# A change to a kernel

A Trainium2 kernel in raw Bass. Each change is traced through the code before it is run; then its result is given, and at the end why.

## The inputs

From the reference program:

~~~python
D_MODEL = 1024
BATCH = 1
SEQ = 512
DEPTH = 1
DEC_BATCH = 8
DEC_SEQ = 8
PAST_LEN = 1024
PAGE_SIZE = 128
N_HEADS = 16
N_KV_HEADS = 2
HEAD_DIM = 64
GROUP = N_HEADS // N_KV_HEADS
WINDOW = 128
ATTN_BLOCK = WINDOW
Q_W = N_HEADS * HEAD_DIM
KV_W = N_KV_HEADS * HEAD_DIM
CONV_DIM = D_MODEL
CONV_WIDTH = 3
IN_SPLITS = (
    Q_W,
    Q_W + KV_W,
    Q_W + 2 * KV_W,
    Q_W + 2 * KV_W + CONV_DIM,
    Q_W + 2 * KV_W + 2 * CONV_DIM,
    Q_W + 2 * KV_W + 3 * CONV_DIM,
    Q_W + 2 * KV_W + 3 * CONV_DIM + D_MODEL,
)
IN_COLS = Q_W + 2 * KV_W + 3 * CONV_DIM + 2 * D_MODEL
N_EXPERTS = 64
TOP_K = 6
N_GROUPS = 8
TOPK_GROUPS = 4
EXPERT_FF = 256
SHARED_FF = 256
ROUTED_SCALE = 2.5
MOE_BLOCK = 128
PLE_DIM = 256
LN_EPS = 1e-5
DN_ALPHA = (2 * DEPTH) ** 0.25
DN_BETA = (8 * DEPTH) ** -0.25
kernel_name = "hybrid_swa_sink_shortconv_moe_deepnorm_step"
~~~

The reference program's inputs, by name, type and shape:

~~~text
x_prompt: float32 [1, 512, 1024]
x_sample: float32 [8, 8, 1024]
p_prompt: float32 [1, 1, 512, 256]
p_sample: float32 [1, 8, 8, 256]
state_win_k: float32 [1, 8, 128, 2, 64]
state_win_v: float32 [1, 8, 128, 2, 64]
state_conv: float32 [1, 8, 2, 1024]
w_in: float32 [1, 1024, 6400]
attn_sinks: float32 [1, 16]
conv_w: float32 [1, 3, 1024]
w_attn_out: float32 [1, 1024, 1024]
w_conv_out: float32 [1, 1024, 1024]
w_o: float32 [1, 1024, 1024]
ln1_g: float32 [1, 1024]
ln1_b: float32 [1, 1024]
w_router: float32 [1, 1024, 64]
router_bias: float32 [1, 64]
w_e_gate: float32 [1, 64, 1024, 256]
w_e_up: float32 [1, 64, 1024, 256]
w_e_down: float32 [1, 64, 256, 1024]
w_s_gate: float32 [1, 1024, 256]
w_s_up: float32 [1, 1024, 256]
w_s_down: float32 [1, 256, 1024]
w_ple_gate: float32 [1, 1024, 1024]
w_ple_proj: float32 [1, 256, 1024]
ln2_g: float32 [1, 1024]
ln2_b: float32 [1, 1024]
~~~

## The kernel

This version passes the check below. Parts that the changes do not touch are left out, as marked.

~~~python
from contextlib import ExitStack
import numpy as np
import concourse.bass as bass
from concourse import mybir
F32 = mybir.dt.float32
F32R = mybir.dt.float32r
BF16 = mybir.dt.bfloat16
I32 = mybir.dt.int32
U32 = mybir.dt.uint32
ALU = mybir.AluOpType
ACT = mybir.ActivationFunctionType
AX = mybir.AxisListType
P = 128
D = 1024
KC = D // P
SEQ, NB_S, S_S = 512, 8, 8
NS = NB_S * S_S
T = SEQ + NS
HALF = T // 2
NT = (T + P - 1) // P
N_HEADS, N_KV, HD = 16, 2, 64
NPAIR_H = N_HEADS // N_KV
WIN = 128
NBLK = SEQ // WIN
KEYS_S = WIN + NS
Q_W, KV_W = N_HEADS * HD, N_KV * HD
PLE = 256
NE, TOPK, NGRP, TOPG = 64, 6, 8, 4
FF = 256
ROUTED_SCALE = 2.5
ALPHA = 2 ** 0.25
LN_EPS = 1e-5
NPE = NE // 2
SLOT = 64
MAXPASS = NPE + T * TOPK // SLOT + 2
BIG = 1e30
PAD_V = 5000.0
COL_K, COL_CB = Q_W, Q_W + 2 * KV_W
COL_CC, COL_CH = COL_CB + D, COL_CB + 2 * D
COL_GA, COL_GC = COL_CB + 3 * D, COL_CB + 4 * D
GW = 256
G_Q, G_GA, G_AO, G_C, G_GC, G_WO, G_PP, G_SG, G_SU, G_PG, G_SD = 1, 5, 9, 13, 25, 33, 37, 38, 39, 40, 44
N_GROUPS_W = 45
def pack_constants():
    neg = -BIG
    ident = np.eye(P, dtype=np.float32)
    q, k = np.arange(P)[:, None] + P, np.arange(2 * P)[None]
    band = (q - k >= 0) & (q - k < WIN)
    first = band & (k >= P)
# ... lines 50 to 61 left out
    iota64 = np.tile(np.arange(64, dtype=np.float32), (P, 1))
    iota128 = np.tile(np.arange(128, dtype=np.float32), (P, 1))
    iota_pass = np.tile(np.arange(MAXPASS, dtype=np.float32), (P, 1))
    side = np.tile((np.arange(NE) % 2 * SLOT).astype(np.float32), (P, 1))
# ... lines 66 to 73 left out
    def __init__(self, base, it=0, per=0):
        self.base = base
        self.v = base + it * per
        self.par = base % 2
        self.half = base // 2 + it * (per // 2)
def decoder_step(nc, x_prompt, x_sample, p_prompt, p_sample, win_k, win_v, conv_state, w_in, sinks,
# ... lines 80 to 83 left out
    with ctx:
        base0 = (nc.sbuf_base + 31) // 32 * 32
        def at(name, shape, dt, off):
            return nc.alloc_sbuf_tensor_at(name, shape, dt, offset=base0 + off)
        def sem(name):
            return ctx.enter_context(nc.semaphore(name))
        o_a, o_c, o_ring = 0, 36864, 73728
# ... lines 91 to 131 left out
        small = [o_h + 22528]
        def sm(name, shape, dt):
            size = {F32: 4, I32: 4, U32: 4, F32R: 4, BF16: 2}[dt] * int(np.prod(shape[1:]))
            t = at(name, shape, dt, small[0])
            small[0] += (size + 31) // 32 * 32
            return t
        ident = sm("ident", [P, P], F32)
# ... lines 139 to 149 left out
        ds = sm("ds", [P, 2, 2], F32)
# ... lines 151 to 161 left out
        tabx = sm("tabx", [P, MAXPASS], U32)
        taby = sm("taby", [P, MAXPASS], U32)
        n_pass = sm("n_pass", [1, NPE], I32)
        cum_pass = sm("cum_pass", [1, NPE], I32)
        stats = at("stats", [P, NT, 4, 6], F32, o_stats)
        proj = ctx.enter_context(nc.psum_tensor("proj", [P, 4, 512], F32))
        att = ctx.enter_context(nc.psum_tensor("att", [P, 4, 512], F32))
        def slot(i):
            return proj[:, 2 * i:2 * i + 2, 0:HALF]
# ... lines 171 to 215 left out
        NTK = NT * TOPK
        hot = at("hot", [P, NTK, NE], F32, 181248)
        picked = at("picked", [P, NTK, NE], F32, 188928)
        tab_a = at("tab_a", [P, TOPK, P], F32, 196608)
        tab_b = at("tab_b", [P, TOPK, MAXPASS], F32, 199680)
        rt = [201792]
        rt_small = [o_a + 30208]
        def rsm(name, shape, dt, pool=rt):
            size = {F32: 4, I32: 4, U32: 4, BF16: 2}[dt] * int(np.prod(shape[1:]))
            t = at(name, shape, dt, pool[0])
            pool[0] += (size + 31) // 32 * 32
            return t
# ... lines 228 to 241 left out
        ebest = rsm("ebest", [P, NT, 8], F32, rt_small)
        eidx = rsm("eidx", [P, NT, 8], U32, rt_small)
        eidx_f = rsm("eidx_f", [P, NT, TOPK], F32, rt_small)
        xg = at("xg", [P, D], F32, 172032)
        xt = at("xt", [P, KC, P], F32, 176128)
        ysb = at("ysb", [P, D], F32, 180224)
        sg = at("sg", [P, FF], F32, 184320)
        g_e = at("g_e", [P, FF], F32, 185344)
        h_e = at("h_e", [P, FF], F32, 186368)
        ht_e = at("ht_e", [P, 2, P], F32, 187392)
        w_exp = [at(f"w_exp{i}", [P, 2, 3 * KC * FF], F32, o) for i, o in enumerate((o_c, o_b))]
        y_buf = [at(f"y_buf{i}", [P, TOPK, D], F32, o) for i, o in enumerate((86016, o_b))]
        g2b2 = at("g2b2", [P, 2, D], F32, 110592)
# ... lines 255 to 257 left out
        nmax = rsm("nmax", [P, NPE], F32)
        npass_i = rsm("npass_i", [P, NPE], I32)
        npass_f = rsm("npass_f", [P, NPE], F32, rt_small)
        cums = [at(f"cums{i}", [P, NPE], F32, o_a + 30208 + 128 * i) for i in range(2)]
        assert rt[0] <= 208640 and rt_small[0] <= o_a + 34816, (rt[0], rt_small[0] - o_a)
        slot_j, col_j = (at(n, [P, NTK], F32, o_a + 34816 + 128 * i)
                                 for i, n in enumerate(("slot_j", "col_j")))
        ssum = at("ssum", [P, NT], F32, o_a + 34816 + 384)
        tab_f = at("tab_f", [P, MAXPASS], F32, o_a + 34816 + 416)
        tab_e = at("tab_e", [P, MAXPASS], F32, o_a + 34816 + 768)
        tab_i = at("tab_i", [P, MAXPASS], I32, o_a + 34816 + 1120)
        tab_s = at("tab_s", [P, MAXPASS], I32, o_a + 34816 + 1472)
        gidx_col = at("gidx_col", [P, 1], U32, o_a + 34816 + 1824)
        sidx_col = at("sidx_col", [P, 1], U32, o_a + 34816 + 1856)
        x2_d = nc.dram_tensor("x2_rows", [T, D], F32)
        y_d = nc.dram_tensor("expert_rows", [T * TOPK, D], F32)
        def tile_bank(t):
            return proj[:, t, :] if t < 4 else att[:, 0, :]
        def pg_bank(t):
            return proj[:, 2 + t, :] if t < 2 else att[:, t - 2, :]
        ld_p, ld_res, ld_rt, ld_ln1, ld_ln2 = (sem(n) for n in ("ld_p", "ld_res", "ld_rt", "ld_ln1", "ld_ln2"))
# ... lines 279 to 286 left out
        pg_ready, pg_read = sem("pg_ready"), sem("pg_read")
        tb_ready, tb_used, routed, res_done = (sem(n) for n in ("tb_ready", "tb_used", "routed", "res_done"))
        sd_ready, sd_read = sem("sd_ready"), sem("sd_read")
        x_zero, gathered, scattered = sem("x_zero"), sem("gathered"), sem("scattered")
        wx = [sem(f"wx{i}") for i in range(2)]
        xtr, xt_a, xt_d = sem("xtr"), sem("xt_a"), sem("xt_d")
        gu_ready, sg_ready, h_ready, htr, ht_ready = (sem(n) for n in ("gu_ready", "sg_ready", "h_ready", "htr", "ht_ready"))
        y_mm, y_a, y_dv = sem("y_mm"), sem("y_a"), sem("y_dv")
# ... lines 295 to 299 left out
        QUADS = [(t, c) for t in range(NT) for c in range(2)]
        CHUNKS_AT = [2, 2, 2, 2, 1, 1, 2, 2, 1, 1]
        def ntok(t):
            return P if t < NT - 1 else NS
        def two(ap):
            return ap.rearrange("p (a n) -> p a n", a=2)
        def row(t, m):
            return t[:, bass.ds(m, 1), :].rearrange("p o n -> p (o n)")
        def halves(g):
            for i in range(2):
                raw, hi, lo = (t[:, g.par, :].rearrange("p (c x n) -> p c x n", c=KC, x=4) for t in (w_raw, w_hi, w_lo))
                yield raw[:, :, i:4:2, :], hi[:, :, 2 * i:2 * i + 2, :], lo[:, :, 2 * i:2 * i + 2, :]
        def split_hi(act, g, used=None, count=None):
            act.wait_ge(w_dma[g.par], (g.half + 1) * 32)
            if used is not None:
                act.wait_ge(used, count)
            elif g.base >= 2:
                act.wait_ge(mm_ready[1], g.v - 1)
            if G_Q <= g.base < G_GA:
                for raw, hi, _ in halves(g):
                    last = nc.scalar.activation(hi, raw, ACT.Copy)
                last.then_inc(hi_done, 1)
            else:
                nc.scalar.activation(w_hi[:, g.par, :], w_raw[:, g.par, :], ACT.Copy).then_inc(hi_done, 1)
        def split_lo(dve, g):
            dve.wait_ge(hi_done, g.v + 1)
            if G_Q <= g.base < G_GA:
                for raw, hi, lo in halves(g):
                    last = nc.vector.tensor_tensor(lo, raw, hi.bitcast(F32), ALU.subtract)
                last.then_inc(w_ready, 1)
            else:
                nc.vector.tensor_tensor(w_lo[:, g.par, :], w_raw[:, g.par, :], w_hi[:, g.par, :].bitcast(F32),
                                        ALU.subtract).then_inc(w_ready, 1)
        def past(e, i):
            e.sem_inc(passed[i], 1)
        def pass_counts(e, p, prev=None):
            return e.value_load(n_pass[0:1, bass.ds(p, 1)], min_val=1, max_val=T // SLOT)
        def total_passes(e):
            return e.value_load(cum_pass[0:1, NPE - 1:NPE], min_val=NPE, max_val=MAXPASS - 1)
        @block.sync
        def _(sp):
            def load(g, w, c0):
                src = w[0].rearrange("(c p) n -> p c n", p=P)[:, :, bass.ds(c0, GW)]
                if g.base >= 2:
                    sp.wait_ge(w_ready, g.v - 1)
                    if not isinstance(g.v, int):
                        past(nc.sync, 4)
                sp.dma_start(w_raw[:, g.par, :].rearrange("p (c n) -> p c n", c=KC),
                             src).then_inc(w_dma[g.par], 32)
            load(Step(0), w_in, COL_K)
            wq = w_in[0][:, 0:Q_W].rearrange("(c p) (h n) -> p c h n", p=P, h=2)
            for j in range(4):
                g = Step(G_Q + j)
                if j:
                    sp.wait_ge(w_ready, g.v - 1)
                for e in range(2):
                    sp.dma_start(w_raw[:, g.par, :].rearrange("p (c h n) -> p c h n", c=KC, h=2)[:, :, e, :],
# ... lines 357 to 361 left out
            with sp.Fori(0, 2) as it:
                for i in range(2):
                    g = Step(G_AO + i, it, 2)
                    sp.wait_ge(w_ready, g.v - 1)
                    past(nc.sync, 4)
                    for e in range(2):
                        sp.dma_start(w_raw[e * HD:(e + 1) * HD, g.par, :].rearrange("p (c n) -> p c n", c=KC),
                                     wao[e][:, :, bass.ds(it * 2 * GW + i * GW, GW)]).then_inc(w_dma[g.par], 16)
            with sp.Fori(0, 2) as it:
                for i in range(6):
# ... lines 372 to 380 left out
            def load_wide(g, w):
                sp.wait_ge(w_ready, g.v - 1)
                sp.dma_start(w_raw[:, g.par, :].rearrange("p (c n) -> p c n", c=2), wide(w)).then_inc(w_dma[g.par], 32)
            load_wide(Step(G_PP), w_pp)
            load(Step(G_SG), w_sg, 0)
            load(Step(G_SU), w_su, 0)
            for j in range(4):
                load(Step(G_PG + j), w_pg, j * GW)
            load_wide(Step(G_SD), w_sd)
            def load_pair(p, i):
                for e in range(2):
                    for k, (w, c) in enumerate(((w_eg, KC), (w_eu, KC), (w_ed, 2))):
                        src = w[0][bass.ds(p * 2 + e, 1)].rearrange("o (p c) n -> p (o c n)", c=c)
                        sp.dma_start(w_exp[i][:, e, k * KC * FF:(k + 1) * KC * FF], src).then_inc(wx[i], 16)
            sp.wait_ge(pg_ready, 4 * NT + 1)
            sp.wait_ge(w_ready, N_GROUPS_W)
            load_pair(0, 0)
            sp.wait_ge(res_done, 1)
            sp.wait_ge(routed, 1)
            load_pair(1, 1)
            with sp.Fori(0, NPE // 2 - 1) as it:
                for i in range(2):
                    done = sp.value_load(cum_pass[0:1, bass.ds(it * 2 + i, 1)], min_val=1, max_val=MAXPASS - 1)
                    sp.wait_ge(y_mm, done)
                    past(nc.sync, 4)
                    load_pair(it * 2 + (2 + i), i)
            k_all = total_passes(sp)
            sp.wait_ge(scattered, k_all * 16 + 16)
            past(nc.sync, 4)
            for t in range(NT):
                w = ntok(t)
                if t >= 2:
                    sp.wait_ge(y_used, t - 1)
                sp.dma_start(y_buf[t % 2][0:w, :, :], y_d[t * P * TOPK:(t * P + w) * TOPK, :]
                             .rearrange("(p j) n -> p j n", j=TOPK)).then_inc(ld_y[t % 2], 16)
            for t in range(NT):
                w = ntok(t)
                sp.wait_ge(y_done, t + 1)
                dst = y_prompt[0, t * P:(t + 1) * P] if t < NT - 1 else y_sample.rearrange("b s n -> (b s) n")
                sp.dma_start(dst, res[0:w, t, :]).then_inc(y_out, 16)
            sp.wait_ge(y_out, NT * 16)
        @block.gpsimd
        def _(pool):
            nc.gpsimd.memset(k_t[:, 0:WIN], 0.0).then_inc(zeroed, 1)
            nc.gpsimd.memset(v_tok[:, 0, :], 0.0).then_inc(zeroed, 1)
            pool.wait_ge(kv_tok_ready, 1)
            pool.dma_start(nk_p[0, 0].rearrange("w g d -> w (g d)"), k_tok[:, 0, :]).then_inc(st_out, 16)
            pool.dma_start(nv_p[0, 0].rearrange("w g d -> w (g d)"), v_tok[:, NT - 1, :]).then_inc(st_out, 16)
            for b in range(NB_S):
                pool.dma_start(nk_s[0, b, WIN - S_S:WIN].rearrange("w g d -> w (g d)"),
                               k_tok[b * S_S:(b + 1) * S_S, 1, :]).then_inc(st_out, 16)
                pool.dma_start(nv_s[0, b, WIN - S_S:WIN].rearrange("w g d -> w (g d)"),
                               v_tok[b * S_S:(b + 1) * S_S, NT, :]).then_inc(st_out, 16)
            pool.wait_ge(cn_out, 1)
            pool.dma_start(nconv_p[0, 0], cn_tok[0:2, :]).then_inc(st_out, 16)
            pool.dma_start(nconv_s[0].rearrange("b j n -> (b j) n"), cn_tok[2:18, :]).then_inc(st_out, 16)
            for g in range(G_SG, N_GROUPS_W):
                pool.wait_ge(w_ready, g)
                pool.wait_ge(hi_done, g + 1)
                nc.gpsimd.tensor_tensor(w_lo[:, g % 2, :], w_raw[:, g % 2, :], w_hi[:, g % 2, :].bitcast(F32),
                                        ALU.subtract).then_inc(w_ready, 1)
            pool.wait_ge(sd_ready, 2 * NT)
            pool.dma_start(g2b2[:, 0, :], ln2_g[0].partition_broadcast(P)).then_inc(scattered, 16)
            nc.gpsimd.memset(xg[:, :], 0.0).then_inc(x_zero, 1)
            pool.wait_ge(routed, 1)
            pool.wait_ge(x2_out, 16 * NT)
            pool.wait_ge(x_zero, 1)
            def gather(k):
                nc.gpsimd.tensor_copy(gidx_col[:, :], tabx[:, bass.ds(k, 1)])
                pool.drain()
                pool.indirect_dma_start(out=xg[:, :], out_offset=None, in_=x2_d[:, :],
                                        in_offset=bass.IndirectOffsetOnAxis(ap=gidx_col[:, 0:1], axis=0),
                                        bounds_check=T - 1, oob_is_err=False).then_inc(gathered, 16)
            gather(0)
            k_all = total_passes(pool)
            with pool.Fori(0, k_all) as k:
                pool.wait_ge(xtr, k + 1)
                past(nc.gpsimd, 3)
                gather(k + 1)
                pool.wait_ge(y_a, k + 2)
                pool.wait_ge(y_dv, k + 2)
                past(nc.gpsimd, 3)
                nc.gpsimd.tensor_copy(sidx_col[:, :], taby[:, bass.ds(k, 1)])
                pool.drain()
                pool.indirect_dma_start(out=y_d[:, :], out_offset=bass.IndirectOffsetOnAxis(ap=sidx_col[:, 0:1], axis=0),
                                        in_=ysb[:, :], in_offset=None, bounds_check=T * TOPK - 1,
                                        oob_is_err=False).then_inc(scattered, 16)
            pool.wait_ge(scattered, k_all * 16 + 16)
            past(nc.gpsimd, 3)
            pool.wait_ge(gathered, k_all * 16 + 16)
            past(nc.gpsimd, 3)
            pool.wait_ge(st_out, (2 + 2 * NB_S + 2) * 16)
            pool.wait_ge(win_out, 32)
        @block.scalar
        def _(act):
            act.dma_start(ident[:, :], const1[:, 0:P]).then_inc(ld_x, 16)
            act.dma_start(x_tok[:, 0:NT - 1, :], xp).then_inc(ld_x, 16)
            act.dma_start(x_tok[0:NS, NT - 1, :], xs).then_inc(ld_x, 16)
# ... lines 479 to 483 left out
            act.dma_start(sel16[:, :], const1[:, C1_W - 16:C1_W]).then_inc(ld_sink, 16)
            act.dma_start(sink16[:, :], sinks[0].partition_broadcast(P)).then_inc(ld_sink, 16)
            act.dma_start(cache_k[:, :, :], win_k[0].rearrange("b w g d -> w b (g d)")).then_inc(ld_ck, 16)
            act.dma_start(cache_v[:, :, :], win_v[0].rearrange("b w g d -> w b (g d)")).then_inc(ld_cv, 16)
# ... lines 488 to 491 left out
            for n, (t, c) in enumerate(QUADS):
                act.wait_ge(tr_x, n + 1)
                w = ntok(t)
                nc.scalar.activation(h_hi[:, 4 * c:4 * c + 4, t * P:t * P + w],
                                     att[:, n % 4, :].rearrange("p (c n) -> p c n", c=4)[:, :, 0:w],
                                     ACT.Copy).then_inc(x_hi, 1)
            split_hi(act, Step(0))
            split_hi(act, Step(1))
            act.wait_ge(mm_ready[0], 1)
            nc.scalar.activation(two(k_t[:, WIN:]), slot(0), ACT.Copy).then_inc(mm_free[0], 1)
            for j in range(4):
                split_hi(act, Step(G_Q + 1 + j))
                act.wait_ge(mm_ready[0], j + 2)
                nc.scalar.activation(two(q_t[:, 2 * j, :]), slot(0), ACT.Copy, scale=HD ** -0.5).then_inc(mm_free[0], 1)
                if j == 0:
                    act.wait_ge(tr_kv, 1)
                    nc.scalar.activation(cache_kt[:, :, :].rearrange("p (a b) n -> p a (b n)", a=2), att[:, 2:4, :],
                                         ACT.Copy).then_inc(ckt_ready, 1)
            act.wait_ge(s_sub, 1)
            nc.scalar.activation(s_s[:, :, :], s_s[:, :, :], ACT.Exp)
# ... lines 512 to 598 left out
            for t in range(NT):
                w = ntok(t)
                act.wait_ge(p_tr, t + 1)
                nc.scalar.activation(pt_hi[:, :, t * P:t * P + w],
                                     att[:, 1 + t % 3, 0:2 * P].rearrange("p (c n) -> p c n", c=2)[:, :, 0:w],
                                     ACT.Copy).then_inc(p_hi, 1)
            act.wait_ge(ld_rt, 48)
            nc.scalar.activation(rw_hi[:, :, :], rw_raw[:, :, :], ACT.Copy).then_inc(rw_h, 1)
            for r0, r1, t0, t1 in ((0, P, 0, NT - 1), (0, NS, NT - 1, NT)):
                act.wait_ge(var_ready, 1)
# ... lines 609 to 611 left out
            for n, (t, c) in enumerate(QUADS):
                w = ntok(t)
                act.wait_ge(pp_ready, n + 1)
                nc.scalar.activation(ppo[0:w, t, c * 512:(c + 1) * 512], proj[0:w, n % 4, :], ACT.Copy).then_inc(pp_read, 1)
            split_hi(act, Step(G_SU), pp_ready, 2 * NT)
            for n, (t, c) in enumerate(QUADS):
                w = ntok(t)
                act.wait_ge(x2_tr, n + 1)
                nc.scalar.activation(xt_hi[:, 4 * c:4 * c + 4, t * P:t * P + w],
                                     att[:, n % 4, :].rearrange("p (c n) -> p c n", c=4)[:, :, 0:w],
                                     ACT.Copy).then_inc(x2_hi, 1)
            for t in range(NT):
                w = ntok(t)
                act.dma_start(x2_d[t * P:t * P + w, :], res[0:w, t, :]).then_inc(x2_out, 16)
            act.wait_ge(rt_ready, 1)
            logits = att[:, 3, 0:NT * NE].rearrange("p (t n) -> p t n", t=NT)
            nc.scalar.activation(scores[:, 0:NT - 1, :], logits[:, 0:NT - 1, :], ACT.Sigmoid)
            nc.scalar.activation(scores[0:NS, NT - 1, :], logits[0:NS, NT - 1, :], ACT.Sigmoid).then_inc(sc_ready, 1)
            for m in range(2):
                act.wait_ge(su_ready, m + 1)
                if m == 0:
                    act.wait_ge(pp_ready, 2 * NT)
                nc.scalar.activation(two(hs_f[:, m, :]), (proj, att)[m][:, 0:2, 0:HALF], ACT.Sigmoid).then_inc(ss_ready, 1)
            split_hi(act, Step(G_PG), su_ready, 2)
            with act.Fori(0, 2) as it:
                for h in range(2):
                    split_hi(act, Step(G_PG + h + 1, it, 2), pg_ready, (it * 2 + h) * NT + 1)
                    for t in range(NT):
# ... lines 640 to 642 left out
                        nc.scalar.activation(sgo[0:w, t, bass.ds((it * 2 + h) * GW, GW)], pg_bank(t)[0:w, 0:GW],
                                             ACT.Sigmoid).then_inc(pg_read, 1)
            act.wait_ge(hs_ready, 2)
            nc.scalar.activation(hs_hi[:, :, :], hs_f[:, :, :], ACT.Copy).then_inc(hs_hd, 1)
            act.wait_ge(sd_ready, 2 * NT)
            act.dma_start(g2b2[:, 1, :], ln2_b[0].partition_broadcast(P)).then_inc(ld_ln2, 16)
            def xt_half(k):
                act.wait_ge(xtr, k + 1)
                nc.scalar.activation(xt[:, 0:4, :].rearrange("p c n -> p (c n)"), proj[:, 0, :], ACT.Copy).then_inc(xt_a, 1)
            xt_half(0)
            act.wait_ge(routed, 1)
            k_all = total_passes(act)
            with act.Fori(0, k_all) as k:
                act.wait_ge(gu_ready, k + 1)
                nc.scalar.activation(sg[:, :], att[:, 0, 0:FF], ACT.Sigmoid).then_inc(sg_ready, 1)
                xt_half(k + 1)
                act.wait_ge(htr, k + 1)
                nc.scalar.activation(ht_e[:, :, :].rearrange("p c n -> p (c n)"), att[:, 1, 0:FF], ACT.Copy).then_inc(ht_ready, 1)
                act.wait_ge(y_mm, k + 1)
                act.wait_ge(scattered, k * 16 + 16)
                nc.scalar.activation(ysb[:, 0:512], proj[:, 2, :], ACT.Copy).then_inc(y_a, 1)
            for t in range(NT):
                w = ntok(t)
                act.wait_ge(var_ready, 2 + t)
                nc.scalar.activation(rstd[0:w, t:t + 1], mv[0:w, t, 1:2], ACT.Sqrt, bias=eps[0:w, :]).then_inc(std_ready, 1)
        @block.tensor
        def _(pe):
# ... lines 670 to 690 left out
            def group(g, src_hi, src_lo):
                for i in range(2):
                    for c in range(KC):
                        chunk(g, i, c, src_hi, src_lo)
# ... lines 695 to 742 left out
                    def pv(mb):
                        pe.wait_ge(pt_read, u0 + 4 * mb + 4 + 1)
                        pe.wait_ge(o_lo, b0 + mb + 1)
                        for c in range(2):
                            for e in range(2):
                                r = slice(e * HD, (e + 1) * HD)
                                last = nc.tensor.matmul(att[r, 3, :], v_blk[h][:, c, r],
                                                        p_t[:, c, e, :, :].rearrange("p m q -> p (m q)"),
                                                        start=(c == 0), stop=(c == 1))
                        last.then_inc(pv_ready, 1)
# ... lines 753 to 816 left out
            def tile_products(g, t, x_hi_, x_lo_, out):
                w = ntok(t)
                whi, wlo = (m[:, g.par, :].rearrange("p (c n) -> p c n", c=KC) for m in (w_hi, w_lo))
                for c in range(KC):
                    for n, (x, v) in enumerate(((x_hi_, whi), (x_hi_, wlo), (x_lo_, whi))):
                        last = nc.tensor.matmul(out, x[:, c, t * P:t * P + w], v[:, c, :],
                                                start=(c == 0 and n == 0), stop=(c == KC - 1 and n == 2))
                return last
            def wide_products(g, t, half, x_hi_, x_lo_, out):
                w = ntok(t)
                whi, wlo = (m[:, g.par, :].rearrange("p (c n) -> p c n", c=2) for m in (w_hi, w_lo))
                for c in range(2):
                    for n, (x, v) in enumerate(((x_hi_, whi), (x_hi_, wlo), (x_lo_, whi))):
                        last = nc.tensor.matmul(out, x[:, c, t * P:t * P + w], v[:, c, half * 512:(half + 1) * 512],
                                                start=(c == 0 and n == 0), stop=(c == 1 and n == 2))
                return last
# ... lines 833 to 913 left out
            def table(it, j, start, stop):
                pe.wait_ge(tb_ready, it * TOPK + j + 1)
                nc.tensor.matmul(att[:, 3, 0:MAXPASS], tab_a[:, j, :], tab_b[:, j, :],
                                 start=start, stop=stop).then_inc(tb_used, 1)
# ... lines 918 to 928 left out
            for n, (t, c) in enumerate(QUADS):
                w = ntok(t)
                if n >= 4:
                    pe.wait_ge(sd_read, n - 3)
                wide_products(Step(G_SD), t, c, hs_hi, hs_lo, proj[0:w, n % 4, :]).then_inc(sd_ready, 1)
            pe.wait_ge(sd_read, 2 * NT)
            def turn(k):
                pe.wait_ge(gathered, k * 16 + 16)
                for c in range(KC):
                    last = nc.tensor.transpose(proj[:, c // 4, c % 4 * P:(c % 4 + 1) * P], xg[:, c:D:KC], ident[:, :])
                last.then_inc(xtr, 1)
            pe.wait_ge(routed, 1)
            turn(0)
            count = pe.alloc_register("pass_count")
            pe.reg_mov(count, 0)
            with pe.Fori(0, NPE // 2) as it:
                for i in range(2):
                    n_of_pair = pass_counts(pe, it * 2 + i)
                    gate_up = [w_exp[i][:, e, 0:2 * KC * FF].rearrange("p (k c n) -> p c k n", k=2, c=KC) for e in range(2)]
                    down = [w_exp[i][:, e, 2 * KC * FF:].rearrange("p (c n) -> p c n", c=2) for e in range(2)]
                    pe.wait_ge(wx[i], it * 96 + 96)
                    past(nc.tensor, 1)
                    with pe.Fori(0, n_of_pair):
                        k = pe.snap(count, min_val=0, max_val=MAXPASS - 2)
                        pe.wait_ge(xt_a, k + 1)
                        pe.wait_ge(xt_d, k + 1)
                        for c in range(KC):
                            for e in range(2):
                                last = nc.tensor.matmul(att[e * SLOT:(e + 1) * SLOT, 0, :], xt[:, c, e * SLOT:(e + 1) * SLOT],
                                                        gate_up[e][:, c, :, :], start=(c == 0), stop=(c == KC - 1))
                        last.then_inc(gu_ready, 1)
                        turn(k + 1)
                        pe.wait_ge(h_ready, k + 1)
                        for c in range(2):
                            last = nc.tensor.transpose(att[:, 1, c * P:(c + 1) * P], h_e[:, c:FF:2], ident[:, :])
                        last.then_inc(htr, 1)
                        pe.wait_ge(ht_ready, k + 1)
                        pe.wait_ge(y_a, k + 1)
                        pe.wait_ge(y_dv, k + 1)
                        for c in range(2):
                            for half in range(2):
                                for e in range(2):
                                    last = nc.tensor.matmul(proj[e * SLOT:(e + 1) * SLOT, 2 + half, :],
                                                            ht_e[:, c, e * SLOT:(e + 1) * SLOT],
                                                            down[e][:, c, half * 512:(half + 1) * 512],
                                                            start=(c == 0), stop=(c == 1))
                        last.then_inc(y_mm, 1)
                        pe.reg_add(count, count, 1)
        @block.vector
        def _(dve):
# ... lines 979 to 1195 left out
            def normalise(t, gb):
                w = ntok(t)
                nc.vector.tensor_scalar(res[0:w, t, :], res[0:w, t, :], mv[0:w, t, 0:1], rstd[0:w, t:t + 1],
                                        ALU.subtract, ALU.mult)
                dve.drain()
                nc.vector.tensor_tensor(res[0:w, t, :], res[0:w, t, :], gb[0:w, 0, :], ALU.mult)
                dve.drain()
                return nc.vector.tensor_tensor(res[0:w, t, :], res[0:w, t, :], gb[0:w, 1, :], ALU.add)
# ... lines 1204 to 1269 left out
            def shared_act(m):
                dve.wait_ge(ss_ready, m + 1)
                ps = (proj, att)[m]
                nc.vector.tensor_tensor(two(hs_f[:, m, :]), ps[:, 0:2, 0:HALF], two(hs_f[:, m, :]), ALU.mult)
                dve.drain()
                nc.vector.tensor_tensor(two(hs_f[:, m, :]), ps[:, 2:4, 0:HALF], two(hs_f[:, m, :]), ALU.mult).then_inc(hs_ready, 1)
            def pick(dst, per_expert):
                for t in range(NT):
                    js = slice(t * TOPK, (t + 1) * TOPK)
                    nc.vector.tensor_tensor(picked[:, js, :], hot[:, js, :],
                                            per_expert[:, t, :].unsqueeze(1).to_broadcast([P, TOPK, NE]), ALU.mult)
                dve.drain()
                nc.vector.reduce_sum(dst, picked[:, :, :], AX.X)
                dve.drain()
# ... lines 1284 to 1305 left out
            dve.drain()
            nc.vector.tensor_scalar(npass_f[:, :], npass_i[:, :], 1.0, None, ALU.max)
            dve.drain()
            nc.vector.tensor_copy(n_pass[:, :], npass_f[0:1, :])
            cur = npass_f
            for s in range(5):
                nxt = cums[s % 2]
                nc.vector.tensor_copy(nxt[:, 0:1 << s], cur[:, 0:1 << s])
                nc.vector.tensor_tensor(nxt[:, 1 << s:], cur[:, 1 << s:], cur[:, 0:NPE - (1 << s)], ALU.add)
                dve.drain()
                cur = nxt
            nc.vector.tensor_copy(cum_pass[:, :], cur[0:1, :])
            nc.vector.tensor_tensor(base64[:, :], cur[:, :], npass_f[:, :], ALU.subtract)
            col_i = col_map[:, :, :].bitcast(I32)
            nc.vector.tensor_scalar(col_i, rank_i[:, :, :], 6, None, ALU.arith_shift_right)
# ... lines 1321 to 1333 left out
            with dve.Fori(0, NT) as it:
                for j in range(TOPK):
# ... lines 1336 to 1338 left out
                    nc.vector.tensor_scalar(tab_b[:, j, :], iota_pass, col_j[:, bass.ds(n, 1)], val[:, bass.ds(n, 1)],
                                            ALU.is_equal, ALU.mult).then_inc(tb_ready, 1)
            dve.wait_ge(tb_used, NTK + TOPK)
            nc.vector.tensor_scalar(tab_e[:, :], att[:, 3, 0:MAXPASS], 0.0, PAD_V, ALU.is_equal, ALU.mult)
            dve.drain()
# ... lines 1344 to 1362 left out
            for n, (t, c) in enumerate(QUADS):
                w = ntok(t)
                dve.wait_ge(sd_ready, n + 1)
                if n == 0:
                    dve.drain()
                r = res[0:w, t, c * 512:(c + 1) * 512]
                nc.vector.tensor_tensor(r, r, proj[0:w, n % 4, :], ALU.add).then_inc(sd_read, 1)
            def xt_half(k):
                dve.wait_ge(xtr, k + 1)
                nc.vector.tensor_copy(xt[:, 4:8, :].rearrange("p c n -> p (c n)"), proj[:, 1, :]).then_inc(xt_d, 1)
            xt_half(0)
            k_all = total_passes(dve)
            with dve.Fori(0, k_all) as k:
                dve.wait_ge(sg_ready, k + 1)
                nc.vector.tensor_tensor(g_e[:, :], sg[:, :], att[:, 0, 0:FF], ALU.mult)
                dve.drain()
                nc.vector.tensor_tensor(h_e[:, :], g_e[:, :], att[:, 0, FF:2 * FF], ALU.mult).then_inc(h_ready, 1)
                xt_half(k + 1)
                dve.wait_ge(y_mm, k + 1)
                dve.wait_ge(scattered, k * 16 + 16)
                nc.vector.tensor_copy(ysb[:, 512:D], proj[:, 3, :]).then_inc(y_dv, 1)
            def finish(t):
                w = ntok(t)
                dve.wait_ge(std_ready, 3 + t)
                nc.vector.reciprocal(rstd[0:w, t:t + 1], rstd[0:w, t:t + 1])
                dve.drain()
                normalise(t, g2b2).then_inc(y_done, 1)
            dve.wait_ge(ld_ln2, 16)
            for t in range(NT):
                w = ntok(t)
                dve.wait_ge(ld_y[t % 2], 16 * (t // 2 + 1))
# ... lines 1394 to 1407 left out
_INS = ["x_prompt", "x_sample", "p_prompt", "p_sample", "state_win_k", "state_win_v", "state_conv", "w_in", "attn_sinks",
        "conv_w", "w_attn_out", "w_conv_out", "w_o", "ln1_g", "ln1_b", "w_router", "router_bias", "w_e_gate", "w_e_up",
        "w_e_down", "w_s_gate", "w_s_up", "w_s_down", "w_ple_gate", "w_ple_proj", "ln2_g", "ln2_b"]
_OUTS = [(1, SEQ, D), (NB_S, S_S, D), (1, 1, WIN, N_KV, HD), (1, 1, WIN, N_KV, HD), (1, 1, 2, D),
         (1, NB_S, WIN, N_KV, HD), (1, NB_S, WIN, N_KV, HD), (1, NB_S, 2, D)]
def kernel(**inputs):
# ... lines 1414 to 1419 left out
    for name, a in data:
        arrays[f"in_{name}_dram"] = a
        args.append(nc.dram_tensor(f"in_{name}_dram", a.shape, mybir.dt.from_np(a.dtype), kind="ExternalInput").ap())
    for i, shape in enumerate(_OUTS):
        args.append(nc.dram_tensor(f"out_{i}_dram", shape, F32, kind="ExternalOutput").ap())
# ... lines 1425 to 1428 left out
~~~

## The check

Each version is built for the chip and then run in the instruction-level simulator with its race detector on. The run must end, and the outputs must be finite and agree with the reference within bounds. A version can fail by a data race, a semaphore race, a deadlock, NaN or inf, wrong values, a read of memory that it has not written, or a refusal by the build. The simulator fills memory that was never written with NaN and refuses most reads of bytes that still belong to an earlier tile.

## Change 1, to the kernel above

~~~diff
--- before.py
+++ after.py
@@ -32,7 +32,7 @@
 LN_EPS = 1e-5
 NPE = NE // 2
 SLOT = 64
-MAXPASS = NPE + T * TOPK // SLOT + 2
+MAXPASS = NPE + T * TOPK // SLOT + 4
 BIG = 1e30
 PAD_V = 5000.0
 COL_K, COL_CB = Q_W, Q_W + 2 * KV_W
@@ -163,6 +163,7 @@
         taby = sm("taby", [P, MAXPASS], U32)
         n_pass = sm("n_pass", [1, NPE], I32)
         cum_pass = sm("cum_pass", [1, NPE], I32)
+        half_all = sm("half_all", [1, 1], I32)
         stats = at("stats", [P, NT, 4, 6], F32, o_stats)
         proj = ctx.enter_context(nc.psum_tensor("proj", [P, 4, 512], F32))
         att = ctx.enter_context(nc.psum_tensor("att", [P, 4, 512], F32))
@@ -218,7 +219,7 @@
         picked = at("picked", [P, NTK, NE], F32, 188928)
         tab_a = at("tab_a", [P, TOPK, P], F32, 196608)
         tab_b = at("tab_b", [P, TOPK, MAXPASS], F32, 199680)
-        rt = [201792]
+        rt = [201856]
         rt_small = [o_a + 30208]
         def rsm(name, shape, dt, pool=rt):
             size = {F32: 4, I32: 4, U32: 4, BF16: 2}[dt] * int(np.prod(shape[1:]))
@@ -242,13 +243,13 @@
         ebest = rsm("ebest", [P, NT, 8], F32, rt_small)
         eidx = rsm("eidx", [P, NT, 8], U32, rt_small)
         eidx_f = rsm("eidx_f", [P, NT, TOPK], F32, rt_small)
-        xg = at("xg", [P, D], F32, 172032)
-        xt = at("xt", [P, KC, P], F32, 176128)
-        ysb = at("ysb", [P, D], F32, 180224)
-        sg = at("sg", [P, FF], F32, 184320)
-        g_e = at("g_e", [P, FF], F32, 185344)
-        h_e = at("h_e", [P, FF], F32, 186368)
-        ht_e = at("ht_e", [P, 2, P], F32, 187392)
+        xg = at("xg", [P, P, KC], F32, 172032)
+        xt = at("xt", [P, KC, P], F32, 180224)
+        ysb = [at(f"ysb{i}", [P, D], F32, 184320 + 4096 * i) for i in range(2)]
+        sg = at("sg", [P, FF], F32, 192512)
+        g_e = at("g_e", [P, FF], F32, 193536)
+        h_e = at("h_e", [P, FF], F32, 194560)
+        ht_e = at("ht_e", [P, 2, P], F32, 195584)
         w_exp = [at(f"w_exp{i}", [P, 2, 3 * KC * FF], F32, o) for i, o in enumerate((o_c, o_b))]
         y_buf = [at(f"y_buf{i}", [P, TOPK, D], F32, o) for i, o in enumerate((86016, o_b))]
         g2b2 = at("g2b2", [P, 2, D], F32, 110592)
@@ -263,12 +264,10 @@
         slot_j, col_j = (at(n, [P, NTK], F32, o_a + 34816 + 128 * i)
                                  for i, n in enumerate(("slot_j", "col_j")))
         ssum = at("ssum", [P, NT], F32, o_a + 34816 + 384)
-        tab_f = at("tab_f", [P, MAXPASS], F32, o_a + 34816 + 416)
-        tab_e = at("tab_e", [P, MAXPASS], F32, o_a + 34816 + 768)
-        tab_i = at("tab_i", [P, MAXPASS], I32, o_a + 34816 + 1120)
-        tab_s = at("tab_s", [P, MAXPASS], I32, o_a + 34816 + 1472)
-        gidx_col = at("gidx_col", [P, 1], U32, o_a + 34816 + 1824)
-        sidx_col = at("sidx_col", [P, 1], U32, o_a + 34816 + 1856)
+        tab_f, tab_e = (at(n, [P, MAXPASS], F32, o_a + 34816 + 416 + 384 * i) for i, n in enumerate(("tab_f", "tab_e")))
+        tab_i, tab_s = (at(n, [P, MAXPASS], I32, o_a + 34816 + 1184 + 384 * i) for i, n in enumerate(("tab_i", "tab_s")))
+        gidx_col = [at(f"gidx_col{i}", [P, 1], U32, o_a + 34816 + 256 + 32 * i) for i in range(2)]
+        sidx_col = [at(f"sidx_col{i}", [P, 1], U32, o_a + 34816 + 320 + 32 * i) for i in range(2)]
         x2_d = nc.dram_tensor("x2_rows", [T, D], F32)
         y_d = nc.dram_tensor("expert_rows", [T * TOPK, D], F32)
         def tile_bank(t):
@@ -287,8 +286,10 @@
         pg_ready, pg_read = sem("pg_ready"), sem("pg_read")
         tb_ready, tb_used, routed, res_done = (sem(n) for n in ("tb_ready", "tb_used", "routed", "res_done"))
         sd_ready, sd_read = sem("sd_ready"), sem("sd_read")
-        x_zero, gathered, scattered = sem("x_zero"), sem("gathered"), sem("scattered")
-        wx = [sem(f"wx{i}") for i in range(2)]
+        x_zero, gathered, idx_ready = sem("x_zero"), sem("gathered"), sem("idx_ready")
+        scattered = [sem(f"scattered{i}") for i in range(2)]
+        w_gu = [sem(f"w_gu{i}") for i in range(2)]
+        w_dn = [sem(f"w_dn{i}") for i in range(2)]
         xtr, xt_a, xt_d = sem("xtr"), sem("xt_a"), sem("xt_d")
         gu_ready, sg_ready, h_ready, htr, ht_ready = (sem(n) for n in ("gu_ready", "sg_ready", "h_ready", "htr", "ht_ready"))
         y_mm, y_a, y_dv = sem("y_mm"), sem("y_a"), sem("y_dv")
@@ -334,8 +335,8 @@
             e.sem_inc(passed[i], 1)
         def pass_counts(e, p, prev=None):
             return e.value_load(n_pass[0:1, bass.ds(p, 1)], min_val=1, max_val=T // SLOT)
-        def total_passes(e):
-            return e.value_load(cum_pass[0:1, NPE - 1:NPE], min_val=NPE, max_val=MAXPASS - 1)
+        def half_passes(e):
+            return e.value_load(half_all[0:1, 0:1], min_val=NPE // 2, max_val=MAXPASS // 2 - 1)
         @block.sync
         def _(sp):
             def load(g, w, c0):
@@ -387,26 +388,46 @@
             for j in range(4):
                 load(Step(G_PG + j), w_pg, j * GW)
             load_wide(Step(G_SD), w_sd)
-            def load_pair(p, i):
+            def load_part(p, i, k, e):
+                w, c = ((w_eg, KC), (w_eu, KC), (w_ed, 2))[k]
+                src = w[0][bass.ds(p * 2 + e, 1)].rearrange("o (r c) n -> r (o c n)", c=c)
+                sp.dma_start(w_exp[i][:, e, k * KC * FF:(k + 1) * KC * FF], src).then_inc((w_gu[i], w_gu[i], w_dn[i])[k], 16)
+            def load_gate_up(p, i, turn):
+                for n, (k, e) in enumerate(((0, 0), (1, 0), (0, 1), (1, 1))):
+                    if n < 2:
+                        if turn is not None:
+                            sp.wait_ge(w_dn[1 - i], turn * 32 + 16 * n + 16)
+                            past(nc.sync, 4)
+                    else:
+                        sp.wait_ge(w_gu[i], (0 if turn is None else turn * 64 + 64 * 1) + 16 * (n - 1))
+                        past(nc.sync, 4)
+                    load_part(p, i, k, e)
+            def load_down(p, i, turn):
                 for e in range(2):
-                    for k, (w, c) in enumerate(((w_eg, KC), (w_eu, KC), (w_ed, 2))):
-                        src = w[0][bass.ds(p * 2 + e, 1)].rearrange("o (p c) n -> p (o c n)", c=c)
-                        sp.dma_start(w_exp[i][:, e, k * KC * FF:(k + 1) * KC * FF], src).then_inc(wx[i], 16)
+                    sp.wait_ge(w_gu[i], (0 if turn is None else turn * 64 + 64) + 48 + 16 * e)
+                    past(nc.sync, 4)
+                    load_part(p, i, 2, e)
             sp.wait_ge(pg_ready, 4 * NT + 1)
             sp.wait_ge(w_ready, N_GROUPS_W)
-            load_pair(0, 0)
+            load_gate_up(0, 0, None)
+            load_down(0, 0, None)
             sp.wait_ge(res_done, 1)
             sp.wait_ge(routed, 1)
-            load_pair(1, 1)
+            load_gate_up(1, 1, None)
+            load_down(1, 1, None)
             with sp.Fori(0, NPE // 2 - 1) as it:
                 for i in range(2):
                     done = sp.value_load(cum_pass[0:1, bass.ds(it * 2 + i, 1)], min_val=1, max_val=MAXPASS - 1)
+                    sp.wait_ge(gu_ready, done)
+                    past(nc.sync, 4)
+                    load_gate_up(it * 2 + (2 + i), i, it + i)
                     sp.wait_ge(y_mm, done)
                     past(nc.sync, 4)
-                    load_pair(it * 2 + (2 + i), i)
-            k_all = total_passes(sp)
-            sp.wait_ge(scattered, k_all * 16 + 16)
-            past(nc.sync, 4)
+                    load_down(it * 2 + (2 + i), i, it)
+            k_half = half_passes(sp)
+            for i in range(2):
+                sp.wait_ge(scattered[i], k_half * 16 + 16)
+                past(nc.sync, 4)
             for t in range(NT):
                 w = ntok(t)
                 if t >= 2:
@@ -440,34 +461,42 @@
                 nc.gpsimd.tensor_tensor(w_lo[:, g % 2, :], w_raw[:, g % 2, :], w_hi[:, g % 2, :].bitcast(F32),
                                         ALU.subtract).then_inc(w_ready, 1)
             pool.wait_ge(sd_ready, 2 * NT)
-            pool.dma_start(g2b2[:, 0, :], ln2_g[0].partition_broadcast(P)).then_inc(scattered, 16)
-            nc.gpsimd.memset(xg[:, :], 0.0).then_inc(x_zero, 1)
+            pool.dma_start(g2b2[:, 0, :], ln2_g[0].partition_broadcast(P)).then_inc(scattered[0], 16)
+            pool.dma_start(g2b2[:, 1, :], ln2_b[0].partition_broadcast(P)).then_inc(scattered[1], 16)
+            nc.gpsimd.memset(xg[:, :, :], 0.0).then_inc(x_zero, 1)
             pool.wait_ge(routed, 1)
             pool.wait_ge(x2_out, 16 * NT)
             pool.wait_ge(x_zero, 1)
-            def gather(k):
-                nc.gpsimd.tensor_copy(gidx_col[:, :], tabx[:, bass.ds(k, 1)])
-                pool.drain()
-                pool.indirect_dma_start(out=xg[:, :], out_offset=None, in_=x2_d[:, :],
-                                        in_offset=bass.IndirectOffsetOnAxis(ap=gidx_col[:, 0:1], axis=0),
+            def gather(k, i, n):
+                nc.gpsimd.tensor_copy(gidx_col[i][:, :], tabx[:, bass.ds(k, 1)]).then_inc(idx_ready, 1)
+                pool.wait_ge(idx_ready, n)
+                past(nc.gpsimd, 3)
+                pool.indirect_dma_start(out=xg[:, :, :].rearrange("p q c -> p (q c)"), out_offset=None, in_=x2_d[:, :],
+                                        in_offset=bass.IndirectOffsetOnAxis(ap=gidx_col[i][:, 0:1], axis=0),
                                         bounds_check=T - 1, oob_is_err=False).then_inc(gathered, 16)
-            gather(0)
-            k_all = total_passes(pool)
-            with pool.Fori(0, k_all) as k:
-                pool.wait_ge(xtr, k + 1)
+            gather(0, 0, 1)
+            pool.wait_ge(xtr, 1)
+            gather(1, 1, 2)
+            k_half = half_passes(pool)
+            with pool.Fori(0, k_half) as it:
+                for i in range(2):
+                    k = it * 2 + i
+                    pool.wait_ge(xtr, k + 2)
+                    past(nc.gpsimd, 3)
+                    gather(k + 2, i, k * 2 + 3)
+                    pool.wait_ge(y_a, k + 2)
+                    pool.wait_ge(y_dv, k + 2)
+                    past(nc.gpsimd, 3)
+                    nc.gpsimd.tensor_copy(sidx_col[i][:, :], taby[:, bass.ds(k, 1)]).then_inc(idx_ready, 1)
+                    pool.wait_ge(idx_ready, k * 2 + 4)
+                    past(nc.gpsimd, 3)
+                    pool.indirect_dma_start(out=y_d[:, :], out_offset=bass.IndirectOffsetOnAxis(ap=sidx_col[i][:, 0:1], axis=0),
+                                            in_=ysb[i][:, :], in_offset=None, bounds_check=T * TOPK - 1,
+                                            oob_is_err=False).then_inc(scattered[i], 16)
+            for i in range(2):
+                pool.wait_ge(scattered[i], k_half * 16 + 16)
                 past(nc.gpsimd, 3)
-                gather(k + 1)
-                pool.wait_ge(y_a, k + 2)
-                pool.wait_ge(y_dv, k + 2)
-                past(nc.gpsimd, 3)
-                nc.gpsimd.tensor_copy(sidx_col[:, :], taby[:, bass.ds(k, 1)])
-                pool.drain()
-                pool.indirect_dma_start(out=y_d[:, :], out_offset=bass.IndirectOffsetOnAxis(ap=sidx_col[:, 0:1], axis=0),
-                                        in_=ysb[:, :], in_offset=None, bounds_check=T * TOPK - 1,
-                                        oob_is_err=False).then_inc(scattered, 16)
-            pool.wait_ge(scattered, k_all * 16 + 16)
-            past(nc.gpsimd, 3)
-            pool.wait_ge(gathered, k_all * 16 + 16)
+            pool.wait_ge(gathered, k_half * 32 + 32)
             past(nc.gpsimd, 3)
             pool.wait_ge(st_out, (2 + 2 * NB_S + 2) * 16)
             pool.wait_ge(win_out, 32)
@@ -644,23 +673,23 @@
                                              ACT.Sigmoid).then_inc(pg_read, 1)
             act.wait_ge(hs_ready, 2)
             nc.scalar.activation(hs_hi[:, :, :], hs_f[:, :, :], ACT.Copy).then_inc(hs_hd, 1)
-            act.wait_ge(sd_ready, 2 * NT)
-            act.dma_start(g2b2[:, 1, :], ln2_b[0].partition_broadcast(P)).then_inc(ld_ln2, 16)
             def xt_half(k):
                 act.wait_ge(xtr, k + 1)
                 nc.scalar.activation(xt[:, 0:4, :].rearrange("p c n -> p (c n)"), proj[:, 0, :], ACT.Copy).then_inc(xt_a, 1)
             xt_half(0)
             act.wait_ge(routed, 1)
-            k_all = total_passes(act)
-            with act.Fori(0, k_all) as k:
-                act.wait_ge(gu_ready, k + 1)
-                nc.scalar.activation(sg[:, :], att[:, 0, 0:FF], ACT.Sigmoid).then_inc(sg_ready, 1)
-                xt_half(k + 1)
-                act.wait_ge(htr, k + 1)
-                nc.scalar.activation(ht_e[:, :, :].rearrange("p c n -> p (c n)"), att[:, 1, 0:FF], ACT.Copy).then_inc(ht_ready, 1)
-                act.wait_ge(y_mm, k + 1)
-                act.wait_ge(scattered, k * 16 + 16)
-                nc.scalar.activation(ysb[:, 0:512], proj[:, 2, :], ACT.Copy).then_inc(y_a, 1)
+            k_half = half_passes(act)
+            with act.Fori(0, k_half) as it:
+                for i in range(2):
+                    k = it * 2 + i
+                    act.wait_ge(gu_ready, k + 1)
+                    nc.scalar.activation(sg[:, :], att[:, 0, 0:FF], ACT.Sigmoid).then_inc(sg_ready, 1)
+                    xt_half(k + 1)
+                    act.wait_ge(htr, k + 1)
+                    nc.scalar.activation(ht_e[:, :, :].rearrange("p c n -> p (c n)"), att[:, 1, 0:FF], ACT.Copy).then_inc(ht_ready, 1)
+                    act.wait_ge(y_mm, k + 1)
+                    act.wait_ge(scattered[i], it * 16 + 16)
+                    nc.scalar.activation(ysb[i][:, 0:512], proj[:, 2, :], ACT.Copy).then_inc(y_a, 1)
             for t in range(NT):
                 w = ntok(t)
                 act.wait_ge(var_ready, 2 + t)
@@ -935,7 +964,7 @@
             def turn(k):
                 pe.wait_ge(gathered, k * 16 + 16)
                 for c in range(KC):
-                    last = nc.tensor.transpose(proj[:, c // 4, c % 4 * P:(c % 4 + 1) * P], xg[:, c:D:KC], ident[:, :])
+                    last = nc.tensor.transpose(proj[:, c // 4, c % 4 * P:(c % 4 + 1) * P], xg[:, :, c], ident[:, :])
                 last.then_inc(xtr, 1)
             pe.wait_ge(routed, 1)
             turn(0)
@@ -946,10 +975,10 @@
                     n_of_pair = pass_counts(pe, it * 2 + i)
                     gate_up = [w_exp[i][:, e, 0:2 * KC * FF].rearrange("p (k c n) -> p c k n", k=2, c=KC) for e in range(2)]
                     down = [w_exp[i][:, e, 2 * KC * FF:].rearrange("p (c n) -> p c n", c=2) for e in range(2)]
-                    pe.wait_ge(wx[i], it * 96 + 96)
+                    pe.wait_ge(w_gu[i], it * 64 + 64)
                     past(nc.tensor, 1)
                     with pe.Fori(0, n_of_pair):
-                        k = pe.snap(count, min_val=0, max_val=MAXPASS - 2)
+                        k = pe.snap(count, min_val=0, max_val=MAXPASS - 3)
                         pe.wait_ge(xt_a, k + 1)
                         pe.wait_ge(xt_d, k + 1)
                         for c in range(KC):
@@ -962,6 +991,7 @@
                         for c in range(2):
                             last = nc.tensor.transpose(att[:, 1, c * P:(c + 1) * P], h_e[:, c:FF:2], ident[:, :])
                         last.then_inc(htr, 1)
+                        pe.wait_ge(w_dn[i], it * 32 + 32)
                         pe.wait_ge(ht_ready, k + 1)
                         pe.wait_ge(y_a, k + 1)
                         pe.wait_ge(y_dv, k + 1)
@@ -1306,7 +1336,6 @@
             dve.drain()
             nc.vector.tensor_scalar(npass_f[:, :], npass_i[:, :], 1.0, None, ALU.max)
             dve.drain()
-            nc.vector.tensor_copy(n_pass[:, :], npass_f[0:1, :])
             cur = npass_f
             for s in range(5):
                 nxt = cums[s % 2]
@@ -1314,7 +1343,19 @@
                 nc.vector.tensor_tensor(nxt[:, 1 << s:], cur[:, 1 << s:], cur[:, 0:NPE - (1 << s)], ALU.add)
                 dve.drain()
                 cur = nxt
-            nc.vector.tensor_copy(cum_pass[:, :], cur[0:1, :])
+            nc.vector.tensor_copy(npass_i[:, :], cur[:, :])
+            dve.drain()
+            nc.vector.tensor_scalar(npass_i[:, :], npass_i[:, :], 1, None, ALU.bitwise_and)
+            dve.drain()
+            nc.vector.tensor_copy(nmax[:, :], npass_i[:, :])
+            dve.drain()
+            nc.vector.tensor_copy(n_pass[:, 0:NPE - 1], npass_f[0:1, 0:NPE - 1])
+            nc.vector.tensor_tensor(n_pass[:, NPE - 1:NPE], npass_f[0:1, NPE - 1:NPE], nmax[0:1, NPE - 1:NPE], ALU.add)
+            nc.vector.tensor_copy(cum_pass[:, 0:NPE - 1], cur[0:1, 0:NPE - 1])
+            nc.vector.tensor_tensor(nmax[0:1, 0:1], cur[0:1, NPE - 1:NPE], nmax[0:1, NPE - 1:NPE], ALU.add)
+            dve.drain()
+            nc.vector.tensor_copy(cum_pass[:, NPE - 1:NPE], nmax[0:1, 0:1])
+            nc.vector.tensor_scalar(half_all[:, :], nmax[0:1, 0:1], 0.5, None, ALU.mult)
             nc.vector.tensor_tensor(base64[:, :], cur[:, :], npass_f[:, :], ALU.subtract)
             col_i = col_map[:, :, :].bitcast(I32)
             nc.vector.tensor_scalar(col_i, rank_i[:, :, :], 6, None, ALU.arith_shift_right)
@@ -1371,23 +1412,24 @@
                 dve.wait_ge(xtr, k + 1)
                 nc.vector.tensor_copy(xt[:, 4:8, :].rearrange("p c n -> p (c n)"), proj[:, 1, :]).then_inc(xt_d, 1)
             xt_half(0)
-            k_all = total_passes(dve)
-            with dve.Fori(0, k_all) as k:
-                dve.wait_ge(sg_ready, k + 1)
-                nc.vector.tensor_tensor(g_e[:, :], sg[:, :], att[:, 0, 0:FF], ALU.mult)
-                dve.drain()
-                nc.vector.tensor_tensor(h_e[:, :], g_e[:, :], att[:, 0, FF:2 * FF], ALU.mult).then_inc(h_ready, 1)
-                xt_half(k + 1)
-                dve.wait_ge(y_mm, k + 1)
-                dve.wait_ge(scattered, k * 16 + 16)
-                nc.vector.tensor_copy(ysb[:, 512:D], proj[:, 3, :]).then_inc(y_dv, 1)
+            k_half = half_passes(dve)
+            with dve.Fori(0, k_half) as it:
+                for i in range(2):
+                    k = it * 2 + i
+                    dve.wait_ge(sg_ready, k + 1)
+                    nc.vector.tensor_tensor(g_e[:, :], sg[:, :], att[:, 0, 0:FF], ALU.mult)
+                    dve.drain()
+                    nc.vector.tensor_tensor(h_e[:, :], g_e[:, :], att[:, 0, FF:2 * FF], ALU.mult).then_inc(h_ready, 1)
+                    xt_half(k + 1)
+                    dve.wait_ge(y_mm, k + 1)
+                    dve.wait_ge(scattered[i], it * 16 + 16)
+                    nc.vector.tensor_copy(ysb[i][:, 512:D], proj[:, 3, :]).then_inc(y_dv, 1)
             def finish(t):
                 w = ntok(t)
                 dve.wait_ge(std_ready, 3 + t)
                 nc.vector.reciprocal(rstd[0:w, t:t + 1], rstd[0:w, t:t + 1])
                 dve.drain()
                 normalise(t, g2b2).then_inc(y_done, 1)
-            dve.wait_ge(ld_ln2, 16)
             for t in range(NT):
                 w = ntok(t)
                 dve.wait_ge(ld_y[t % 2], 16 * (t // 2 + 1))
~~~

### Trace

1. The diff in order.
   - MAXPASS 88 → 90; new `half_all`; `rt` base moves up 64 bytes.
   - `xg` becomes `[P, P, KC]`; `xt`, `sg`, `g_e`, `h_e`, `ht_e` move; `ysb` becomes two buffers.
   - `tab_e`, `tab_i` and `tab_s` move; `gidx_col` and `sidx_col` become pairs.
   - `scattered` becomes a pair, `idx_ready` is new, `wx` splits into `w_gu` and `w_dn`.
   - `half_passes` replaces `total_passes`.
   - SP: `load_part`, `load_gate_up`, `load_down`; the steady loop loads gate/up after `gu_ready` and down after `y_mm`.
   - Pool: both g2b2 halves, a gather two ahead, a loop unrolled by two.
   - ACT and DVE: loops unrolled by two, g2b2 load and `ld_ln2` wait gone.
   - PE: transpose slice `xg[:, :, c]`, waits on `w_gu` and `w_dn`.
   - DVE: padding of the pass total to an even number.

2. SBUF places. MAXPASS = 32 + 3456 // 64 + 4 = 32 + 54 + 4 = 90. `tab_b` takes 6 * 90 * 4 = 2160 bytes, 199680 to 201840, below 201856. `xg` is 172032–176128, `xt` 180224–184320, `ysb` 184320–188416 and 188416–192512, `sg` to 193536, `g_e` to 194560, `h_e` to 195584, `ht_e` to 196608, where `tab_a` begins. The new places lie over `hot` (181248–188928) and `picked` (188928–196608). The first write there is `xt_half(0)`, behind `xtr >= 1`, behind PE's `pe.wait_ge(routed, 1)`. The routing reads come before that. The `rt` pool's total is partly out of sight, so it cannot be formed.

3. The table area at o_a + 34816: `slot_j` 0–120, `col_j` 128–248, `gidx_col` 256 and 288, `sidx_col` 320 and 352, `ssum` 384–404, `tab_f` 416–776, `tab_e` 800–1160, `tab_i` 1184–1544, `tab_s` 1568–1928. The end is 36744 relative to the base with `o_a` = 0, under `o_c` = 36864. Nothing overlaps.

4. Parity arithmetic on DVE. `npass_i` receives the cumulative sum, is masked with 1, and `nmax` takes it as float; drains separate each dependent pair. Example: a total of 41 gives parity 1, the last pair gains one pass, the total is 42 and `half_all` is 21. For total 40 nothing is added. The write of `nmax[0:1, 0:1]` reads element 31, a different word. PE then runs the sum of `n_pass`, equal to twice `half_all`. Could the extra pass harm data? Its column has no token, so `tab_e` supplies PAD_V = 5000 through lines partly out of sight, above both T - 1 = 575 and 3455; the transfers drop it.

5. Table indices. `half_all` is bounded by 44, so `it` is at most 43, k at most 87, and `gather(k + 2)` reads column 89 of 90. In bounds.

6. Pool's `idx_ready`: `gather(0, 0, 1)` gives 1, `gather(1, 1, 2)` gives 2. At k = 0, the gather makes 3 and waits 3; the scatter copy makes 4 and waits 4. At k = 1: 5 and 6. The counts agree. `gather(1)` waits for `xtr` 1, so `xg` has been read by turn 0. At loop k, `xtr >= k + 2` needs turn k + 1, which PE issues after gate/up of pass k. PE needs `gathered` (k + 2) * 16, supplied already. No cycle there.

7. `scattered[i]`: the g2b2 DMAs bring each to 16. Pass k = 2 * it + i writes `ysb[i]` after `it * 16 + 16`, i.e. after the scatter of pass k - 2. The final value is k_half * 16 + 16. Does removing `ld_ln2` leave g2b2 unguarded? DVE waits on `ld_y`, and SP issues those loads after both `scattered[i]` waits, which cover the g2b2 DMAs. Ordered.

8. SP, first loads. `load_gate_up(0, 0, None)`: parts 0 and 1 unguarded, then waits on `w_gu[0]` for 16 and 32; `load_down` waits for 48 and 64. The total issued into `w_gu[0]` is 64, so all can be met. Pair 1 does the same with `w_gu[1]`: it ends at 64, and `w_dn[1]` at 32. Some of these waits are for a part of what is in flight (16 with two DMAs out). Such a value, as the Trainium skill's DMA page states, does not say which transfer landed. These waits guard no buffer, however: PE waits for 64 of `w_gu[i]`. They only throttle issue. Whether the detector objects to them is not settled by the printed code.

9. Steady loop, it = 0, i = 0: `load_gate_up(2, 0, 0)`. Parts 0 and 1 wait `w_dn[1]` for 16 and 32, available from pair 1. Part 2 waits `w_gu[0]` for `turn * 64 + 64 * 1` + 16 = 80. Previous total 64, two new parts reach 96, so 80 is met. Part 3 waits 96, met. Down waits `it * 64 + 64 + 48` = 112 and 128; total 128. Met.

10. Steady loop, it = 0, i = 1: the call is `load_gate_up(it * 2 + (2 + i), i, it + i)`, so p = 3, i = 1, turn = 1. Parts 0 and 1 wait `w_dn[0]` for `1 * 32 + 16` = 48 and 64; pair 2's down loads bring `w_dn[0]` to 64, so both pass. Part 2 then waits `w_gu[1]` for `turn * 64 + 64 * 1 + 16 * (2 - 1)` = 64 + 64 + 16 = 144. What can `w_gu[1]` hold? Pair 1 gave 64, and parts 0 and 1 of pair 3 give 32: 96. Is there another incrementer? `load_part` is the only one, SP alone calls it, and SP is standing at this wait. The value stays at 96 and 144 is never reached.

11. Could `turn` mean something else that closes the gap? `turn = it + i` fits the other buffer's `w_dn[1 - i]` count, where buffer 0 is one load ahead when i = 1. The count for the same buffer must be (it + 1) * 64, i.e. 64 here. The formula gives 128 when i = 1. `load_down` receives `it` and computes 64 + 48 = 112, consistent with the lower base. The mismatch of 64 is real at the first trip.

12. Consequences. PE works through pairs 0, 1 and 2, whose weights land. For pair 3 it waits `w_gu[1]` for `1 * 64 + 64` = 128 against 96. Pool, ACT and DVE then wait on `xtr`, `gu_ready` and `sg_ready`. The loop has NPE // 2 - 1 = 15 trips regardless of data, so this trip always runs.

13. Weighing. The stall in step 10 is certain on every schedule. The partial waits in step 8 come earlier but are only a possible objection, as they protect no bytes. No value is wrong before the stall, and memory places hold. The forecast is a hang, with SP stuck at `w_gu[1] >= 144`.

Verdict before the run: it deadlocks (chance of passing: 3 in 100).

### Result

The version failed with a semaphore race.

~~~text
SemaphoreRace: SP (I-397) waits for semaphore $206 w_gu0 >= 16, which can be met by SP (I-394) (incremented it to 16) and also by SP (I-395) (incremented it to 32): on hardware the wait may pass after either.
~~~

## Trying a fix

Step 8 found the partial wait: I-397 is `load_gate_up(0, 0, None)` at n = 2, wanting 16 of `w_gu0` while I-394 and I-395 can each supply it. Full-count waits of 32 and 64 cure it, `w_dn` likewise; step 10's `w_gu[1]` base is mended too.

~~~diff
--- before.py
+++ after.py
@@ -397,13 +397,13 @@
                     if n < 2:
                         if turn is not None:
-                            sp.wait_ge(w_dn[1 - i], turn * 32 + 16 * n + 16)
+                            sp.wait_ge(w_dn[1 - i], turn * 32 + 32)
                             past(nc.sync, 4)
-                    else:
-                        sp.wait_ge(w_gu[i], (0 if turn is None else turn * 64 + 64 * 1) + 16 * (n - 1))
+                    elif n == 2:
+                        sp.wait_ge(w_gu[i], (0 if turn is None else turn * 64 + 64 * (1 - i)) + 32)
                         past(nc.sync, 4)
                     load_part(p, i, k, e)
             def load_down(p, i, turn):
                 for e in range(2):
-                    sp.wait_ge(w_gu[i], (0 if turn is None else turn * 64 + 64) + 48 + 16 * e)
+                    sp.wait_ge(w_gu[i], (0 if turn is None else turn * 64 + 64) + 64)
                     past(nc.sync, 4)
                     load_part(p, i, 2, e)
~~~

Each SP weight wait now counts every increment issued so far to its semaphore, and later increments follow the wait. In trip 0, pair 3 waits 96 and then 128 on `w_gu[1]`, both reachable; pair 2 waits the same on `w_gu[0]`. The dropped n = 3 wait protected no bytes. The remaining risk is a hidden fault, chiefly two scatters into `y_d` in flight together or the unseen `rt` total. A pass is likelier than not. Chance of passing: 80 in 100.

The patched version passed the check.

The run confirms that the edits to the `w_gu` waits and the one to the `w_dn` wait pass together; no run tested one alone, and the patched version was not run on a chip. The patch cures the race and the stall. It gives up an overlap: part 2 now waits for part 1 too, and the first down load waits for all four gate and up loads. The pair waits on `w_dn` lose the same staggering. Part 3 has no wait of its own any more and is issued right after part 2.

## Why change 1 failed

The deciding rule comes from the check, which lists a semaphore race as a failure of its own. For a wait for at least a count on a semaphore that loads raise by 16 each, an increment left out of the count is safe only when it is ordered after the wait or after the increments that the wait counted; two loads issued back to back have neither order. Before the change the six loads of a pair shared `wx[i]`, whose only wait was for the full multiple of 96.

The second fault has its own rule: SP alone issues the loads that raise `w_gu`, so a count it awaits must be reachable from loads it has already issued.

On a chip this race is harmless to data. The Trainium skill's DMA page says only the full count proves that data landed, and PE does wait for the full 64 before using gate and up weights. The early waits merely pace issue. The hang in the same code would reach a chip (not run).

The trace in hindsight. Step 8 found the place but stopped: it noted 16 awaited "with two DMAs out", then said that whether the detector objects "is not settled by the printed code". The check lists a semaphore race beside a data race, so a wait that protects no bytes can still fail it. Step 13 then demoted it "as they protect no bytes" and ranked the later stall above it, though SP meets the race long before the steady loop.

The stall of steps 10 and 11 survives a recount and is a real second fault, though no run showed it, since the race came first. The patched version removes it: with `64 * (1 - i)`, pair 3 awaits 64 + 0 + 32 = 96 on `w_gu[1]`, which pair 1 and two parts of pair 3 supply.

To carry over. When loads sharing one semaphore gain waits for a partial count, check at each such wait which of them may still be in flight. If two that nothing orders can each supply the value, this check reports a semaphore race even where the wait only paces issue.
